# A change to a kernel

A Trainium2 kernel in Tile. Each change is traced through the code before it is run; then its result is given, and at the end why.

## The inputs

From the reference program:

~~~python
D_MODEL = 1024
BATCH = 1
SEQ = 1024
DEPTH = 1
DEC_BATCH = 1
DEC_SEQ = 32
PAST_LEN = 512
CHUNK = 64
H_A = 4
DK_A = 128
DV_A = 256
GATE_RANK = 16
GATE_TAU = 16.0
H_B = 8
HD_B = 64
BAND_CHUNKS = 8
REL_CLIP = 128
D_FF = 2816
CONV_W = 3
PLE_DIM = 256
EPS = 1e-6
QK_A = H_A * DK_A
V_A = H_A * DV_A
W_B = H_B * HD_B
REACH = BAND_CHUNKS * CHUNK
IN_SIZES = (QK_A, QK_A, V_A, V_A, GATE_RANK, W_B, W_B, W_B, D_MODEL, D_MODEL)
N_IN = sum(IN_SIZES)
kernel_name = 'hybrid_gla_chunkband_stream_step'
_drawn_inputs = setup_inputs
def setup_inputs(seed: int = 0) -> dict:
    key = jax.random.key(seed)
    ks = iter(jax.random.split(key, 32))
    nrm = lambda shape, scale: scale * jax.random.normal(next(ks), shape, jnp.float32)
    gain = lambda shape: 1.0 + nrm(shape, 0.01)
    lc = min(REACH, PAST_LEN)
    return {
        'x_prompt': nrm((BATCH, SEQ, D_MODEL), 1.0),
        'x_sample': nrm((DEC_BATCH, DEC_SEQ, D_MODEL), 1.0),
        'cache_attn_k': nrm((DEPTH, DEC_BATCH, lc, H_B, HD_B), 1.0),
        'cache_attn_v': nrm((DEPTH, DEC_BATCH, lc, H_B, HD_B), 1.0),
        'state_gla': nrm((DEPTH, DEC_BATCH, H_A, DK_A, DV_A), 1.0),
        'state_conv': nrm((DEPTH, DEC_BATCH, CONV_W - 1, D_FF), 1.0),
        'p_prompt': nrm((DEPTH, BATCH, SEQ, PLE_DIM), 1.0),
        'p_sample': nrm((DEPTH, DEC_BATCH, DEC_SEQ, PLE_DIM), 1.0),
        'g_pre_mix': gain((DEPTH, D_MODEL)),
        'w_in': nrm((DEPTH, D_MODEL, N_IN), D_MODEL ** -0.5),
        'w_a2': nrm((DEPTH, GATE_RANK, QK_A), GATE_RANK ** -0.5),
        'b_a2': nrm((DEPTH, QK_A), 0.1),
        'g_gla': gain((DEPTH, V_A)),
        'rel_bias': nrm((DEPTH, H_B, 2 * REL_CLIP + 1), 0.1),
        'w_br_a': nrm((DEPTH, V_A, D_MODEL), V_A ** -0.5),
        'w_br_b': nrm((DEPTH, W_B, D_MODEL), W_B ** -0.5),
        'w_out': nrm((DEPTH, D_MODEL, D_MODEL), D_MODEL ** -0.5),
        'g_post_mix': gain((DEPTH, D_MODEL)),
        'g_pre_ffn': gain((DEPTH, D_MODEL)),
        'w_up': nrm((DEPTH, D_MODEL, 2 * D_FF), D_MODEL ** -0.5),
        'conv_w': nrm((DEPTH, CONV_W, D_FF), CONV_W ** -0.5),
        'conv_b': nrm((DEPTH, D_FF), 0.02),
        'w_down': nrm((DEPTH, D_FF, D_MODEL), D_FF ** -0.5),
        'g_post_ffn': gain((DEPTH, D_MODEL)),
        'g_pre_ple': gain((DEPTH, D_MODEL)),
        'w_ple_gate': nrm((DEPTH, D_MODEL, D_MODEL), D_MODEL ** -0.5),
        'w_ple': nrm((DEPTH, PLE_DIM, D_MODEL), PLE_DIM ** -0.5),
        'g_post_ple': gain((DEPTH, D_MODEL)),
    }
def setup_inputs(seed=0):
    import zlib
    import numpy as np
    out = dict(_drawn_inputs(seed))
    spreads = {}
    factors = {'g_pre_mix': 3.649,
     'g_gla': 36.903,
     'rel_bias': 19.592,
     'g_post_mix': 35.787,
     'g_pre_ffn': 32.343,
     'conv_b': 21.021,
     'g_post_ffn': 196.482,
     'g_pre_ple': 193.336,
     'g_post_ple': 200.0,
     'cache_attn_k': 8.0,
     'cache_attn_v': 8.0,
     'state_conv': 4.205}
    for name, (base, spread) in spreads.items():
        noise = np.random.default_rng([zlib.crc32(name.encode()), seed]).standard_normal(out[name].shape)
        drawn = base * np.exp(spread * noise) if base else spread * noise
        out[name] = __import__('jax').numpy.asarray(drawn.astype(out[name].dtype))
    for name, factor in factors.items():
        out[name] = (out[name] * factor).astype(out[name].dtype)
    return out
~~~

## The kernel

This version passes the check below. Parts that the changes do not touch are left out, as marked.

~~~python
import contextlib
import itertools
import numpy as np
import concourse.bass as bass
import concourse.bacc as bacc
import concourse.tile as tile
from concourse import mybir
from concourse.bass_utils import run_bass_kernel_spmd
from concourse.masks import make_identity
F32 = mybir.dt.float32
F32R = mybir.dt.float32r
U8 = mybir.dt.uint8
AF = mybir.ActivationFunctionType
ALU = mybir.AluOpType
P = 128
D = 1024
KT = 8
NP = 1024
NS = 32
T = NP + NS
CHUNKS = ((0, 352), (352, 704), (704, 1056))
NC = len(CHUNKS)
# ... lines 23 to 45 left out
GA_DENSE = 4
# ... lines 47 to 87 left out
WS_ENG = (0, 0, 0, 0)
# ... lines 89 to 98 left out
def emit(tc, a):
    nc = tc.nc
    ve, ac, po, pe, dma = nc.vector, nc.scalar, nc.gpsimd, nc.tensor, nc.sync
# ... lines 102 to 106 left out
    def pool(name, bufs=1, side="left"):
        return tc.alloc_tile_pool(name=name, bufs=bufs, side=side, reuse_waits="tile")
    def tl(p, shape, dt=F32, tag=None, bufs=None):
        tag = tag or nm("t")
        kw = {} if bufs is None else {"bufs": bufs}
        return p.tile(list(shape), dt, name=nm(tag), tag=tag, **kw)
    psum = tc.alloc_tile_pool(name="psum", bufs=1, space=bass.MemoryType.PSUM, reuse_waits="tile")
    banks = [6, 2, 0]
    dram = tc.alloc_tile_pool(name="dram", bufs=1, space=bass.MemoryType.DRAM)
    def low(n):
        return tc.high_priority(offset=-n) if n else contextlib.nullcontext()
    def hp_if(f):
        return tc.high_priority() if f else contextlib.nullcontext()
    def repsum(spec):
        nonlocal psum
        psum.release()
        psum = tc.alloc_tile_pool(name=nm("psum"), bufs=1, space=bass.MemoryType.PSUM, reuse_waits="tile")
        banks[:] = spec
    def ps_mm():
        return tl(psum, [P, 512], tag="mm", bufs=banks[0])
    def ps_two():
        return tl(psum, [P, 2, 512], tag="two", bufs=banks[2])
    def ps_one():
        return tl(psum, [P, 512], tag="one", bufs=banks[1])
    cst = pool("cst")
    wp = pool("wp")
    ev = pool("ev0")
    evb = [4]
    def evt():
        return tl(ev, [P, T], tag="ev", bufs=evb[0])
# ... lines 137 to 148 left out
    def chunk(c):
        return slice(*CHUNKS[c])
# ... lines 151 to 159 left out
    def weights(src, eng=po, parts=1):
        raw = tl(wp, [P, KT, P], tag="raw", bufs=2)
        n = KT // parts
        for i in range(0, KT, n):
            dma.dma_start(raw[:, i : i + n], src[:, i : i + n])
        n = min(n, KT // 2)
        hi, lo = [], []
        with tc.high_priority():
            for i in range(0, KT, n):
                if i % (KT // 2) == 0:
                    hi.append(tl(wp, [P, KT // 2, P], F32R, tag="whi", bufs=4))
                    lo.append(tl(wp, [P, KT // 2, P], F32R, tag="wlo", bufs=4))
                b, d = slice(i, i + n), slice(i % 4, i % 4 + n)
                ac.activation(hi[-1][:, d], raw[:, b], AF.Copy)
                eng.tensor_tensor(lo[-1][:, d], raw[:, b], hi[-1][:, d], op=ALU.subtract)
        return hi, lo
# ... lines 176 to 186 left out
    def product(ps, hi, lo, blocks, xh, xl, first=True, last=True):
        n = len(blocks)
        for i, (b, kt) in enumerate(blocks):
            h, l = hi[b // 4][:, b % 4], lo[b // 4][:, b % 4]
            pe.matmul(ps, h, xh(kt), start=(first and i == 0), stop=False)
            pe.matmul(ps, h, xl(kt), start=False, stop=False)
            pe.matmul(ps, l, xh(kt), start=False, stop=(last and i == n - 1))
    def split_hi_lo(hi, lo, src):
        ac.activation(hi, src, AF.Copy)
        ve.tensor_tensor(lo, src, hi, op=ALU.subtract)
# ... lines 197 to 200 left out
        ps = ps_one()[:, :n]
# ... lines 202 to 215 left out
        ac.activation(y0, y0, AF.Exp, scale=-0.5)
        ve.tensor_tensor(t, y0, y0, op=ALU.mult)
        ve.scalar_tensor_tensor(t, t, -0.5, ps, op0=ALU.mult, op1=ALU.mult)
        ve.scalar_tensor_tensor(out, t, 1.5, y0, op0=ALU.add, op1=ALU.mult)
    def sum_squares(acc, i, src, eps_term, tmp, add=ve):
# ... lines 221 to 230 left out
    HT, HC = T // 2, T // 4
    one, two = slice(0, HT), slice(HT, T)
    HK = KT // 2
    up1, up2 = slice(0, HK), slice(HK, KT)
    def v2(t):
        return t.rearrange("p (j c) -> p j c", j=2)
    def ps_pair():
        return tl(psum, [P, 2, 512], tag="two", bufs=banks[2])
# ... lines 239 to 259 left out
    for kt in range(2):
        ac.dma_start(pin[:, kt, chunk(0)], a["p"][kt, :, chunk(0)])
    log_exp()
    def raw_load(src, parts=1):
        raw = tl(wp, [P, KT, P], tag="raw", bufs=2)
# ... lines 265 to 268 left out
    def raw_split(raw, p=wp, eng=ve, n=KT // 2, names=("whi", "wlo"), bufs=4):
        hi, lo = [], []
# ... lines 271 to 281 left out
        for kt in range(2):
# ... lines 283 to 288 left out
        for kt in range(2):
# ... lines 290 to 318 left out
        for j, ps in enumerate(ys[h.start][1]):
            ac.activation(y[:, j * HC : (j + 1) * HC], ps, AF.Ln)
        ac.activation(y, y, AF.Exp, scale=-0.5)
# ... lines 322 to 324 left out
        ve.tensor_tensor(t, y, y, op=ALU.mult)
        for j, ps in enumerate(parts):
            s = slice(j * HC, (j + 1) * HC)
            ve.scalar_tensor_tensor(t[:, s], t[:, s], -0.5, ps, op0=ALU.mult, op1=ALU.mult)
        ve.scalar_tensor_tensor(rs, t, 1.5, y, op0=ALU.add, op1=ALU.mult)
# ... lines 330 to 345 left out
        ve.tensor_tensor(l, raws[n], h, op=ALU.subtract)
# ... lines 347 to 365 left out
    S = {0: [lambda: p_split(1)], 2: [lambda: x_square(one, 0)], 3: [lambda: p_split(2), lambda: x_square(one, 1)],
# ... lines 367 to 374 left out
    for g, (n, c) in enumerate(PLE):
        s = chunk(c)
        hi, lo = wple[n // 4]
        ps = ps_mm()[:, : s.stop - s.start]
# ... lines 379 to 392 left out
    def plain_half(n, h, hook=lambda k: None):
        hi, lo = wfirst[n + 2]
# ... lines 395 to 402 left out
        for j, ps in enumerate(pss):
# ... lines 404 to 414 left out
        for j, ps in enumerate(pss):
# ... lines 416 to 494 left out
    d_ga = tl(dram, [8, P, T], tag="d_ga")
# ... lines 496 to 498 left out
    def in_strassen(n1, n2, f, d1, d2, gain=None):
        raw = early.pop("raw", None)
# ... lines 501 to 504 left out
        a11, a12, a21, a22 = raw[0][:, up1], raw[0][:, up2], raw[1][:, up1], raw[1][:, up2]
# ... lines 506 to 528 left out
        p1 = v2(tl(dq, [P, HT], tag="p1", bufs=1))
        q = v2(tl(dq, [P, HT], tag="c22", bufs=1))
        X = ps_pair()
# ... lines 532 to 538 left out
        s1 = plus(a21, a22, ALU.add)
        s2 = plus(s1, a11, ALU.subtract)
# ... lines 541 to 543 left out
        ve.tensor_tensor(c12, p1, Y_, op=ALU.add)
# ... lines 545 to 547 left out
        ve.tensor_tensor(q, p1, Z_, op=ALU.add)
# ... lines 549 to 551 left out
        s3 = plus(a11, a21, ALU.subtract)
        mul(Y, weight(s3), "t3", False, True)
        ve.tensor_tensor(c22, q, Y_, op=ALU.add)
        s4 = plus(a12, s2, ALU.subtract)
        mul(Z, weight(s4), "b22", False, True)
        ve.tensor_tensor(c12, c12, Z_, op=ALU.add)
# ... lines 558 to 562 left out
        ve.tensor_tensor(c21, p1, Y_, op=ALU.add)
# ... lines 564 to 581 left out
    def project(n, evac):
        hi, lo = weights(a["w_in"][n])
# ... lines 584 to 596 left out
    d_tb = tl(dram, [8, P, T], tag="d_tb")
# ... lines 598 to 603 left out
    B, HA, X, R, S = {}, {}, {}, {}, {}
# ... lines 605 to 652 left out
    tiles = gate_tiles[:1] + [t for hp in (1, 2, 3) for t in band_tiles(hp)] + head_tiles(0) + gate_tiles[1:2]
# ... lines 654 to 657 left out
    units = [(i, c) for i in range(FIRST) for c in range(NC)]
    units += [(FIRST + n, c) for n, c in ((0, 0), (1, 0), (0, 1), (1, 1), (0, 2), (1, 2))]
    fill = {"raw": {}, "w": {}, "at": 0, "load": 0, "split": 0, "now": None, "done": []}
    def load_tile():
        i = fill["load"]
        if i < len(tiles):
            fill["raw"][i] = tl(wp, [P, KT, P], tag="raw", bufs=2)
            dma.dma_start(fill["raw"][i], a["w_in" if i < FIRST else "w_br_b"][tiles[i][0]])
            fill["load"] += 1
    def split_tile():
        i = fill["split"]
        if i < fill["load"]:
            for half in range(2):
                split_half(half)
    def split_half(half):
        i = fill["split"]
        if i < fill["load"]:
            raw = fill["raw"][i][:, up2 if half else up1]
            h, l = [tl(wp, [P, HK, P], F32R, tag=t, bufs=4) for t in ("whi", "wlo")]
            split_hi_lo(h, l, raw)
# ... lines 678 to 682 left out
    def gate_rows(n2):
        for n in (2 * n2, 2 * n2 + 1):
            GB[n] = tl(bo, [P, T], tag=f"gb{n}") if n2 else evt()
            dma.dma_start(GB[n], d_gb[n])
    def times_gate(n, s, last):
        def evac(ps):
            ve.tensor_tensor(GB[n][:, s], ps, GB[n][:, s], op=ALU.mult)
            if last:
                dma.dma_start(d_tb[n], GB[n])
        return evac
    def unit_parts(i, c):
        hi, lo = fill["w"][i]
        s = chunk(c)
        if i < FIRST:
            jobs = [(KT, 0, xh, xl, lambda ps: tiles[i][1](ps, s))]
        else:
            jobs = [(KT // 2, n, OB["h"], OB["l"], times_gate(2 * tiles[i][0] + n, s, c == NC - 1)) for n in range(2)]
        at = 0
        for cnt, n, h, l, evac in jobs:
            ps = (ps_one if (i, c, n) == (FIRST + 1, NC - 1, 0) else ps_mm)()[:, : s.stop - s.start]
            for k in range(cnt):
                b = 4 * n + k
                wh, wl = hi[b // 4][:, b % 4], lo[b // 4][:, b % 4]
# ... lines 706 to 708 left out
                at += 1
                if k == cnt - 1:
                    fill["done"].append(lambda ps=ps, evac=evac: evac(ps))
                if at % 3 == 0:
                    yield
        yield
    def piece():
        if fill["now"] is None:
            if fill["at"] == len(units):
                return
            fill["now"] = unit_parts(*units[fill["at"]]), 0
        parts, n = fill["now"]
        next(parts)
        fill["now"] = (parts, n + 1) if n < 2 else None
        if n == 0:
            i, c = units[fill["at"]]
# ... lines 725 to 728 left out
        if n == 2:
            fill["at"] += 1
# ... lines 731 to 734 left out
    def band_constants():
        raw = tl(bp, [P, 640], tag="s", bufs=3)[:80, :512]
        mf = tl(bp, [P, 7, 64], tag="mf")
        po.memset(raw, 0.0)
# ... lines 739 to 743 left out
        for c in range(2):
            for l in range(7):
                yield
                m = 1 << l
                po.memset(mf[:, l], 1.0)
                v = mf[:, l].rearrange("p (n m) -> p n m", m=m)
                pat = [[-2 * m, 64 // m], [0, m]]
                po.affine_select(out=v, in_=v, pattern=pat, compare_op=ALU.is_ge, fill=0.0, base=(c - 1) * m, channel_multiplier=1)
                pat = [[2 * m, 64 // m], [0, m]]
                po.affine_select(out=v, in_=v, pattern=pat, compare_op=ALU.is_ge, fill=0.0, base=(2 - c) * m - 1, channel_multiplier=-1)
# ... lines 754 to 756 left out
    def band_loads(hp):
        d = B.setdefault(hp, {})
        d["kc"] = tl(bp, [P, 512], tag="kc")
        dma.dma_start(d["kc"], a["cache_k"][hp])
        d["cv"] = tl(bp, [P, 4, P], tag="cv")
        dma.dma_start(d["cv"], a["cache_v"][hp])
    def prepare(g):
        hp, hd = divmod(g, 2)
        d = B[hp]
        r = slice(64 * hd, 64 * hd + 64)
        o = slice(64 - 64 * hd, 128 - 64 * hd)
        if hd == 0:
            band_loads(hp)
        qs, kh, kl = [tl(bp, [P, w], F32R, tag=f"{x}{hd}") for x, w in (("qs", T), ("kh", T + 512), ("kl", T + 512))]
        vs = tl(bp, [P, 13, P], F32R, tag=f"vs{hd}")
        bias = tl(bp, [P, NS + 640], tag="bias", bufs=2)
        dma.dma_start(bias, a["rel"][2 * hp + hd])
        po.memset(bias[64:128, NS : NS + 64], NEG)
        po.memset(bias[0:64, NS + 576 : NS + 640], NEG)
        d[hd] = qs, kh, kl, vs, bias
        parts = [(slice(0, HT), d["k"][:, one]), (slice(HT, T), d["k"][:, two]), (slice(T, T + 512), d["kc"])]
# ... lines 778 to 793 left out
        ve.tensor_tensor(qs[o, one], d["q"][r, one], qs[r, one], op=ALU.subtract)
        dma.dma_start(kl[o].bitcast(F32), kl[r].bitcast(F32))
        yield
        ps = ps_one()
        for j in range(8):
            pe.transpose(ps[:, 64 * j : 64 * j + 64], d["v"][r, j * P : (j + 1) * P], ident[r, r])
        src = ps.rearrange("p (j f) -> p j f", f=64)
        ac.activation(vs[:, 0:8, r], src, AF.Copy)
        ve.tensor_tensor(qs[o, two], d["q"][r, two], qs[r, two], op=ALU.subtract)
        ve.tensor_tensor(vs[:, 0:8, o], src, vs[:, 0:8, r], op=ALU.subtract)
        yield
        ps = ps_one()
# ... lines 806 to 812 left out
    def band_head(hp, hd):
        r = slice(64 * hd, 64 * hd + 64)
        o = slice(64 - 64 * hd, 128 - 64 * hd)
        d = B.setdefault(hp, {})
        d["exp"] = []
        def probs(q0, nq, k0, w, b0):
            qs, kh, kl, vs, bias = d[hd]
# ... lines 820 to 823 left out
            for i in range(h):
                ks = slice(k0 + i * wh, k0 + (i + 1) * wh)
# ... lines 826 to 832 left out
            d["exp"].append(lambda: ac.activation(s, s, AF.Exp, scale=-1.0, bias=sm[:nq], accum_out=d["sums"][hd][:nq, q0 // P : q0 // P + 1]))
            return s
        def transposed(parts, nq, out):
# ... lines 836 to 838 left out
            tv = tp[: parts[0][2], : len(parts) * nq].rearrange("p (b q) -> p b q", q=nq)
            ac.activation(out[0], tv, AF.Copy)
            ve.tensor_tensor(out[1], tv, out[0], op=ALU.subtract)
# ... lines 842 to 845 left out
        def pair(t):
# ... lines 847 to 849 left out
            at = {(k, j): 2 * i + j for i, k in enumerate(both) for j in range(2)}
            at[use[1][-1], 1] = 9 if full else 2 * len(both) + 1
            if full:
                at[use[0][0], 0] = 8
            got = {}
            def first(j):
                w = len(use[j]) * P
                got[j] = probs((2 * t + j) * P, P, use[j][0] * P, w, 640 - w)
            def second(j):
                if j == 0:
                    for x in "hl":
                        got[x] = tl(bp, [P, 10, P], F32R, tag="pt", bufs=3)
                ks = both if full or j == 0 else list(use[1])
                a0 = at[ks[0], j]
                transposed([(got[j], (k - use[j][0]) * P, P) for k in ks], P, [got[x][:, a0 : a0 + 2 * len(ks) - 1 : 2] for x in "hl"])
                if j == 1 and full:
                    transposed([(got[0], 0, P), (got[1], 4 * P, P)], P, [got[x][:, 8:10] for x in "hl"])
            def third():
                vs = d[hd][3]
                ps = ps_one()
                work = [(k, 0, 2) for k in both] + [(k, j, j + 1) for j in range(2) for k in use[j] if k not in both]
                for i, (k, j0, j1) in enumerate(work):
                    a0 = at[k, j0]
                    for x in "hl":
                        pe.matmul(ps[:, j0 * P : j1 * P], vs[:, k], got[x][:, a0 : a0 + j1 - j0],
                                  start=(i == 0 and x == "h"), stop=(i == len(work) - 1 and x == "l"))
                gather(ps, 256, d["ob"][r, 256 * t : 256 * t + 256])
            return [(lambda: first(0), lambda: second(0), None), (lambda: first(1), lambda: second(1), third)]
        def sample():
            got = {}
            def first():
                got["s"] = probs(NP, NS, NP, 512 + NS, -NS)
            def second():
                p = got["p"] = tl(bp, [P, 10, P], F32R, tag="pt", bufs=3)
                transposed([(got["s"], NS + b * P, P) for b in range(4)], NS, [p[:, :4, x : x + NS] for x in (0, NS)])
                transposed([(got["s"], 0, NS)], NS, [p[:NS, 4:5, x : x + NS] for x in (0, NS)])
            def third():
                vs = d[hd][3]
                ps = ps_one()
                for k in range(5):
                    n = P if k < 4 else NS
                    pe.matmul(ps[:, : 2 * NS], vs[:n, 8 + k], got["p"][:n, k, : 2 * NS], start=(k == 0), stop=(k == 4))
                t = tl(bp, [P, 256], tag="ot", bufs=2)[r, : 2 * NS]
                ac.activation(t, ps[o, : 2 * NS], AF.Copy)
                ve.tensor_tensor(t, ps[r, : 2 * NS], t, op=ALU.add)
# ... lines 895 to 900 stand in the diff
        for t in d["sums"]:
            po.memset(t, 1.0)
    def band_end(hp):
        d = B[hp]
        for hd in range(2):
            ve.reciprocal(d["sums"][hd], d["sums"][hd])
        dma.dma_start(d_ob[hp], d["ob"])
        yield
        ps = ps_one()
        for hd in range(2):
            pe.transpose(ps[:9, hd * P : hd * P + P], d["sums"][hd], ident)
        inv = tl(bp, [P, 256], tag="ot", bufs=2)[:9]
        ac.activation(inv, ps[:9, : 2 * P], AF.Copy)
        dma.dma_start(d_inv[hp].rearrange("h (n q) -> n h q", q=P), inv.rearrange("n (h q) -> n h q", q=P))
        yield
    def decays(h):
        g = HA[h]
        b = ub = tl(gp, [P, T], tag="b", bufs=1) if h else evt()
        alr = (tl(ev, [P, T], F32R, tag="ev", bufs=evb[0]) if h else tl(bp, [P, T], F32R, tag="qs0"))[:80]
        ua = evt() if h else tl(bp, [P, T + 512], tag="kh0")[:, :T]
        po.dma_start(alr, d_alr)
        yield
        for c in range(NC):
            s = chunk(c)
# ... lines 925 to 929 left out
        ac.activation(ua, ua, AF.Exp, scale=-1.0)
        yield
        ac.activation(ua, ua, AF.Ln, bias=1.0)
        yield
        for n in range(9):
            s = slice(n * P, min(T, n * P + P))
# ... lines 936 to 957 left out
        bo, ps = blocks(both[:, 1], 1), g["ps"]
# ... lines 959 to 972 left out
    B[0] = {x: evt() for x in "kqv"}
    for i, x in enumerate("qkv"):
        dma.dma_start(B[0][x], d_b0[i])
    for x in "kv":
        dma.dma_start(a[f"o_{x}p"][0], B[0][x][:, 512:NP])
        dma.dma_start(a[f"o_{x}s"][0], B[0][x][:, NP:])
# ... lines 979 to 985 left out
    for i in range(18):
        if i >= 8:
            next(steps, None)
        flush()
        piece()
    WORK = [w for hp in range(4) for hd in range(2) for w in band_head(hp, hd)]
    NW = len(WORK) // 8
    end, made = iter(()), band_constants()
    for i in range(len(WORK) + SK + 1):
        g, j = divmod(i, NW)
        hp, hd = divmod(g, 2)
        if g < 8:
            if j == 0:
                if hd == 0:
                    band_sums(hp)
                steps = prepare(g + 1) if g < 7 else decays(0)
            if j == 3 and hd == 0:
                B[hp]["ob"] = evt()
            WORK[i][0]()
            B[hp]["exp"].pop()()
# ... lines 1006 to 1011 stand in the diff
            WORK[n][2]()
        if SK <= i < len(WORK) + SK:
            WORK[i - SK][1]()
        flush()
        if i % 2 or g == 8:
            piece()
        next(end, None)
        if n >= 0 and n % (2 * NW) == 2 * NW - 1:
            end = band_end(n // (2 * NW))
            next(end)
    flush()
    while fill["now"]:
        piece()
        flush()
    next(end)
    bp.release()
    repsum((2, 6, 0))
    d_oa = tl(dram, [8, P, T], tag="d_oa")
    gp = pool("gp")
    SEGS = [(0, 256), (256, 256), (512, 256), (768, 288)]
# ... lines 1032 to 1034 left out
    for t in scores:
        po.memset(t, 0.0)
    po.memset(scores_s, 0.0)
# ... lines 1038 to 1044 left out
        ps = ps_one()
# ... lines 1046 to 1050 left out
    def seg(u):
        h, s = divmod(u, 4)
# ... lines 1053 to 1056 left out
    def differences(u, ls):
        g, h, s, t0, nt = seg(u)
        b = g["b"]
        if ls[0] == 1:
            X[u] = tl(gp, [P, 8, 288], tag="x", bufs=2)
        x = X[u]
        for l in ls:
            m, w = 1 << l, level_width(l, nt)
            bv = b[:, 0, t0 : t0 + w]
            at, ref = [bass.AP(bv.tensor, bv.offset + o, [bv.ap[0], [2 * m, w // (2 * m)], [T + e, 2], [d, m]]) for o, e, d in ((0, m, 1), (m - 1, 0, 0))]
            ve.tensor_tensor(x[:, l - 1, :w].rearrange("p (n h m) -> p n h m", h=2, m=m), at, ref, op=ALU.subtract)
    def exponentials(u, ls):
        g, h, s, t0, nt = seg(u)
        x = X[u]
        for l in ls:
# ... lines 1072 to 1077 left out
            if l == 6:
                for o in range(0, 256, 64):
                    later, n = o // 64 % 2, (t0 + o) // P
                    d = (o + P) % 256 if later else o
                    ac.activation(x[:, 5, d : d + 64], g["b"][:, 0, t0 + o : t0 + o + 64], AF.Exp, scale=(-1.0 if later else 1.0) / TAU,
                                  bias=g["refs"][:, 9 + 8 * later + n : 10 + 8 * later + n])
# ... lines 1084 to 1088 left out
    def factors(u, ls):
        g, h, s, t0, nt = seg(u)
        x = X[u]
# ... lines 1092 to 1096 left out
                    ve.tensor_tensor(x[:, 6:8, 256:nt], x[:, 6:8, 256:nt], g["ps"][:, : 2 * NS].rearrange("p (a j) -> p a j", a=2), op=ALU.mult)
# ... lines 1098 to 1106 left out
    def level_bank(u, l):
        return R[u]["lo" if l < 4 else "hi"][:, 128 * (l % 4) : 128 * (l % 4) + 128]
    def level_start(u):
        g, h, s, t0, nt = seg(u)
        r = R.setdefault(u, {})
        r.update({"dg": ps_one(), "lo": ps_one(), "hi": ps_one()})
# ... lines 1113 to 1122 left out
    def level_products(u, between):
        g, h, s, t0, nt = seg(u)
        x = X[u]
# ... lines 1126 to 1146 left out
        ps = ps_one()[:, :P]
# ... lines 1148 to 1150 left out
    def key_turns(u):
# ... lines 1152 to 1154 left out
        for n, o, w in r["ns"]:
            pe.transpose(kp[:w, o : o + P], X[u][:, 6, o : o + w], ident)
    def key_copies(u):
        r = R[u]
        kt = r["kt"] = tl(gp, [P, 2, P], tag="kt", bufs=1)
        ac.activation(kt, r["kp"][:, :256].rearrange("p (c t) -> p c t", t=P), AF.Copy)
# ... lines 1161 to 1184 left out
    def updates(u):
# ... lines 1186 to 1188 left out
        for i in range(2):
            pe.matmul(up[:, 256 * i : 256 * i + 256], r["kt"][:, i], g["vt"][:, r["ns"][i][0]], start=True, stop=True)
# ... lines 1191 to 1203 left out
    def outputs(u):
        g, h, s, t0, nt = seg(u)
        r, x = R[u], X[u]
        ps = r["o"] = ps_one()
# ... lines 1208 to 1220 left out
    def rows(h, t0, nt):
        return slice(2 * h, 2 * h + 2), slice(None), slice(t0, t0 + nt)
# ... lines 1223 to 1236 left out
    def squares_a(u):
        r = R[u]
        parts = parts_of(u)
        v = r["sums"] = tl(gp, [P, 3], tag="sums", bufs=2)
        t = r["t"] = tl(gp, [P, 3, 256], tag="ot", bufs=1)
        if len(parts) > 2:
            po.memset(v, 1.0)
        for w, i, ps in parts:
# ... lines 1245 to 1247 left out
    def roots(u):
# ... lines 1249 to 1251 left out
        ac.activation(y, r["sums"][:, :n], AF.Ln)
        ac.activation(y, y, AF.Exp, scale=-0.5)
        v, rs = r["sums"][:, :n], tl(gp, [P, 3], tag="rs", bufs=2)[:, :n]
        ve.scalar_tensor_tensor(v, y, -0.5, v, op0=ALU.mult, op1=ALU.mult)
        ve.tensor_tensor(v, v, y, op=ALU.mult)
        ve.scalar_tensor_tensor(rs, v, 1.5, y, op0=ALU.add, op1=ALU.mult)
# ... lines 1258 to 1260 left out
        for w, i, ps in parts_of(u):
# ... lines 1262 to 1264 left out
        ps = r["ot"] = ps_one()
# ... lines 1266 to 1272 left out
    def results(u):
        g, h, s, t0, nt = seg(u)
        r = R.pop(u)
        X.pop(u)
# ... lines 1277 to 1280 left out
        dma.dma_start(d_oa[rows(h, t0, nt)].rearrange("j p t -> p j t"), o[:, :, :nt])
    HD = FT // 2
    d_ws = tl(dram, [4, 4, P, HD * P], tag="d_ws")
# ... lines 1284 to 1286 left out
    def weight_sum(i, m, at):
        x, y = WSUMS[i]
        po.dma_start(d_ws[i, m, 0:1, 0:1], at)
        po.dma_start(d_ws[i, m], x[m])
        po.dma_start(d_ws[i, m], y[m], accum_op=ALU.add)
# ... lines 1292 to 1298 left out
    next(chain)
    next(chain)
# ... lines 1301 to 1307 left out
    for f in chain:
        pass
# ... lines 1310 to 1315 left out
    while fill["at"] < 3 * 15 + 1:
        piece()
        flush()
    def branch_rows():
        both = tl(gp, [P, 5 * T // 2], tag="kq", bufs=2)[:, : 2 * T].rearrange("p (i t) -> p i t", i=2)
        OB["t"] = [both[:, 0], both[:, 1], evt(), evt()]
        r = tl(gp, [P, 9, 256], tag="vt", bufs=2).rearrange("p n v -> p (n v)")
        for k, t in enumerate(OB["t"]):
            dma.dma_start(t, d_ob[k])
            rb = r[:, k % 2 * T : k % 2 * T + T]
            for hd in range(2):
                dma.dma_start(rb[64 * hd : 64 * hd + 64], d_inv[k, hd, :T].partition_broadcast(64))
            yield
            ve.tensor_tensor(t, t, rb, op=ALU.mult)
    def branch_split(c):
        for k, t in enumerate(OB["t"]):
            h, l, t = OB["h"][:, k, chunk(c)], OB["l"][:, k, chunk(c)], t[:, chunk(c)]
# ... lines 1333 to 1337 left out
    need = [fill["at"] + n / 30 for n in range(82, 82 * 12 + 1, 82)]
    need += [3 * FIRST - (3 * FIRST - need[-1]) * n / 3 for n in (2, 1)]
    level_start(0)
    for u in range(16):
        h, s = divmod(u, 4)
        if s == 0:
            if h == 3:
                rows_times = branch_rows()
                next(rows_times, None)
# ... lines 1347 to 1351 left out
        weight_sum(h, s, X[u][0:1, 0, 0:1])
# ... lines 1353 to 1355 left out
        if s == 3:
            next(chain, None)
        def states():
# ... lines 1359 to 1363 left out
            if s == 3:
                next(chain, None)
# ... lines 1366 to 1392 left out
        if s == 3:
            next(chain, None)
# ... lines 1395 to 1409 left out
        if u >= 12:
            next(rows_times, None)
        flush()
        n = (5, 4, 2, 0)[s]
        steps_of(lambda: next(chain, None), n - n // 2)
# ... lines 1415 to 1417 left out
        steps_of(lambda: next(chain, None), n // 2)
        piece()
        if u == 14:
            while fill["at"] < 3 * FIRST:
                piece()
                flush()
            xp.release()
            key_copies(15)
            bo = pool("bo", side="right")
            for x in "hl":
                OB[x] = tl(bo, [P, 4, T], F32R, tag="b" + x)
            branch_split(0)
            split_tile()
            load_tile()
            gate_rows(1)
        roots(u)
        if u < 14 and fill["at"] + (fill["now"] or (0, 0))[1] / 3 < need[u]:
            piece()
        if u == 13:
            next(rows_times, None)
            gate_rows(0)
    flush()
    piece()
    flush()
    piece()
    flush()
    output_copies(15)
    output_turns(15)
    results(15)
    while fill["at"] < len(units):
        if fill["at"] == len(units) - 1 and fill["now"] is None:
            split_tile()
# ... lines 1450 to 1467 stand in the diff
            n = 2 * n2 + i
            g = evt()
# ... lines 1470 to 1503 stand in the diff
    zp = pool("zp", side="right")
    wo = pool("wo", side="right")
    def split_into(p, src, n, eng=ve):
        raw = tl(wp, [P, KT, P], tag="raw", bufs=2)
        dma.dma_start(raw, src)
        hi, lo = [], []
        for b in (slice(0, KT // 2), slice(KT // 2, KT)):
            hi.append(tl(p, [P, KT // 2, P], F32R, tag="ahi", bufs=n))
            lo.append(tl(p, [P, KT // 2, P], F32R, tag="alo", bufs=n))
            ac.activation(hi[-1], raw[:, b], AF.Copy)
            eng.tensor_tensor(lo[-1], raw[:, b], hi[-1], op=ALU.subtract)
        return hi, lo
    def pairs(t):
        return [t[:, k : k + 2] for k in range(0, KT, 2)]
    def newton(out, ps, tmp):
        y, t = [tl(tmp, [P, CW], tag=n, bufs=1) for n in ("y0", "y1")]
        ac.activation(y, ps, AF.Ln)
        ac.activation(y, y, AF.Exp, scale=-0.5)
        ve.tensor_tensor(t, y, y, op=ALU.mult)
        ve.scalar_tensor_tensor(t, t, -0.5, ps, op0=ALU.mult, op1=ALU.mult)
        ve.scalar_tensor_tensor(out, t, 1.5, y, op0=ALU.add, op1=ALU.mult)
    def squares(tmp, acc, i, src, later=False):
        if i == 0:
            ac.activation(acc, src, AF.Square)
            return None
        sq = tl(tmp, [P, 2, CW], tag="sq", bufs=2 if tmp is zp else 1)
        ac.activation(sq, src, AF.Square)
# ... lines 1531 to 1535 left out
        if later:
# ... lines 1537 to 1541 left out
    def norm_steps(tmp, c, z, acc, g, resid, keep, g_next, dst, spill=None, used=(CW,) * 4):
        s = chunk(c)
# ... lines 1544 to 1558 left out
        nres = 4 if tmp is zp else 2
        def load(i):
            res.append(tl(tmp, [P, 2, CW], tag="res", bufs=nres))
            dma.dma_start(res[i], both(resid, i))
        def times(i, g, r):
            if g is None:
# ... lines 1565 to 1568 left out
        for i in range(nres):
            load(i)
# ... lines 1571 to 1576 left out
        for i in range(KT // 2):
# ... lines 1578 to 1581 left out
            if len(res) < KT // 2:
                load(len(res))
            po.dma_start(both(keep, i), zs[i])
# ... lines 1585 to 1597 left out
        for i in range(KT // 2):
            times(i, g_next, rstd(s))
            if spill is not None:
                po.dma_start(both(spill, i), zs[i])
# ... lines 1602 to 1613 left out
    def norm_part(count):
        for i in range(count):
            next(norm, None)
    def out_weights(n):
        if n < KT:
            wout[n] = weights(a["w_out"][n], ve) if n < 2 else split_into(wo, a["w_out"][n], 12)
    upraw, wup = {}, {}
    def up_load(i):
        if i < len(AHEAD):
            if i % 5 < 2:
                upraw[i] = tl(wp, [P, KT, P], tag="raw", bufs=2)
# ... lines 1625 to 1627 left out
    def up_split(i, p):
        if i < len(AHEAD):
            h, l = [tl(wp, [P, HK, P], F32R, tag=t, bufs=4) for t in ("whi", "wlo")]
            split_hi_lo(h, l, upraw[i][:, p * HK : p * HK + HK])
# ... lines 1632 to 1634 left out
    for c in range(NC):
        s = chunk(c)
        z = tl(zp, [P, KT, CW], tag="z", bufs=2)
        acc = tl(zp, [P, 2, CW], tag="accz", bufs=1)
        for n in range(KT):
            hi, lo = wout[n]
            ps = ps_mm()
            product(ps[:, :CW], hi, lo, [(k, k) for k in range(KT)], lambda k: mh[:, k, s], lambda k: ml[:, k, s])
# ... lines 1643 to 1646 left out
            if c == NC - 1 and n in (3, 4):
                up_load(n - 3)
            if c == NC - 1 and n in (4, 5):
# ... lines 1650 to 1662 left out
        norm = norm_steps(zp, c, z, acc, None, a["x"], d_x1, G_PRE_FFN,
                          lambda i, s=s: [t[:, 2 * i : 2 * i + 2, s] for t in (hh, hl)], d_hn,
                          (min(CW, max(0, HT - s.start)),) * 2 + (CW,) * 2)
        if c < NC - 1:
            next(norm)
            for i in rest or ():
                pass
        else:
            norm = itertools.chain(rest, norm)
    wo.release()
    d_b = tl(dram, [7, HD, P, T // 2], tag="d_b")
    fp = pool("fp")
    GW = 2 + NP + 2 + NS
    def up_buffers(f):
        gx = tl(fp, [P, GW], tag="gx", bufs=3)
        av = tl(fp, [P, T], tag="av", bufs=3)
        po.memset(gx[:, 0:2], 0.0)
        po.tensor_copy(gx[:, NP + 2 : NP + 4], convst[:, f])
        return gx, av
    def activate(f, gx, av):
        for i in activate_steps(f, gx, av):
            pass
    def activate_steps(f, gx, av):
# ... lines 1686 to 1692 left out
        po.tensor_copy(convo[:, f, 0:2], gx[:, NP : NP + 2])
        po.tensor_copy(convo[:, f, 2:4], gx[:, GW - 2 : GW])
# ... lines 1695 to 1698 left out
        for o, g, neg in ((slice(0, HT), slice(0, HT), not top), (slice(HT, NP), slice(HT, NP), top), (slice(NP, T), slice(NP + 2, None), top)):
# ... lines 1700 to 1704 left out
        def to(x, q, **kw):
            o = d_b[q, k].rearrange("q p t -> p q t")
            po.dma_start(o, x if len(x.shape) == 3 else x.unsqueeze(1).to_broadcast([P, o.shape[1], HT]), **kw)
        both, sm = av.rearrange("p (q t) -> p q t", q=2), gc[:, :HT] if f == FT - 1 else tl(sw, [P, HT], tag="sm", bufs=1)
        ve.tensor_tensor(sm, av[:, one], av[:, two], op=ALU.add)
        if top:
            to(both, slice(0, 5, 4))
            to(sm, slice(1, 4))
        else:
            to(both, slice(5, 7))
            to(av[:, two], slice(2, 5, 2), accum_op=ALU.add)
            to(sm, slice(3, 4), accum_op=ALU.add)
    d_e = tl(dram, [len(AHEAD), P, T], tag="d_e")
    XS = {}
    def quarter_sums():
        XS["b11"] = [t[:, up1, one] for t in (hh, hl)]
        XS["b21"] = [t[:, up2, one] for t in (hh, hl)]
        XS["b22"] = [t[:, up2, two] for t in (hh, hl)]
        XS["t4"] = [t[:, up1, two] for t in (hh, hl)]
        XS["t3"] = [tl(sr, [P, HK, HT], F32R, tag="t3" + x) for x in "hl"]
        for n in ("t1", "t2"):
            XS[n] = [tl(sp, [P, HK, HT], F32R, tag=n + x, bufs=1) for x in "hl"]
        of = (("t4", HK, one), ("t1", 0, one), ("t3", 0, two), ("t2", HK, two))
        for n, r, h in of:
            for k in range(HK):
# ... lines 1730 to 1740 left out
        for k in range(HK):
            b11, b22, b12, b21 = [XS[f"t{n}"][1].bitcast(F32)[:, k] for n in range(1, 5)]
            t = dict(zip(("t1", "t3", "t2"), p1_tiles(2) + [tl(sw, [P, HT], tag="c22", bufs=1)]), t4=tl(sw, [P, HT], tag="ws", bufs=3))
            for n, x, y in (("t1", b12, b11), ("t3", b22, b12)):
# ... lines 1745 to 1757 left out
    def ahead_product(X, i, p, js=(0, 1)):
        h, l = wup[i, p]
        xh_, xl_ = [t[:, p * HK : p * HK + HK] for t in (hh, hl)]
# ... lines 1761 to 1766 left out
    def ahead_out(X, av, p, js=(0, 1)):
# ... lines 1768 to 1772 left out
    def up_ahead():
        X, av, done, at = {}, {}, [], [0]
# ... lines 1775 to 1777 left out
        def step(i, p, js, after=()):
# ... lines 1779 to 1819 left out
    def up_strassen(f):
        raw = [tl(wp, [P, KT, P], tag="raw", bufs=2), sw_raw()[:, : KT * P].rearrange("p (k c) -> p k c", c=P)]
        for r, n in zip(raw, (f, FT + f)):
            dma.dma_start(r, a["w_up"][n])
        a11, a12, a21, a22 = raw[0][:, up1], raw[0][:, up2], raw[1][:, up1], raw[1][:, up2]
# ... lines 1825 to 1847 left out
        p1 = v2(p1_tiles(1)[0])
# ... lines 1849 to 1857 left out
        if not ahead:
            X = ps_pair()
# ... lines 1860 to 1862 left out
        s1 = plus(a21, a22, ALU.add, WS_ENG[0])
        s2 = plus(s1, a11, ALU.subtract, WS_ENG[1])
        if f == FT - 1:
# ... lines 1866 to 1871 left out
            s3 = plus(a11, a21, ALU.subtract, WS_ENG[2])
# ... lines 1873 to 1875 left out
            V, U = ps_pair(), ps_pair()
            V_, U_ = V[:, :, :HC], U[:, :, :HC]
            W = ps_pair()
# ... lines 1879 to 1896 left out
        ve.tensor_tensor(c12, p1, Y_, op=ALU.add)
# ... lines 1898 to 1902 left out
        ve.tensor_tensor(q, p1, Z_, op=ALU.add)
# ... lines 1904 to 1906 left out
        s3 = plus(a11, a21, ALU.subtract, WS_ENG[2])
# ... lines 1908 to 1911 left out
        ve.tensor_tensor(c12, c12, Z_, op=ALU.add)
        mul(Y, weight(a22, WL_ENG[6]), "t4", False, True)
        ve.tensor_tensor(c21, p1, Y_, op=ALU.add)
# ... lines 1915 to 1925 left out
    sx = pool("sx")
# ... lines 1927 to 1933 left out
    WSRC = (quarter_of(0, 0), d_ws[1], d_ws[2], quarter_of(1, 1), quarter_of(0, 1), d_ws[0], d_ws[3])
# ... lines 1935 to 1957 left out
    def row_split(p, i):
# ... lines 1959 to 1961 left out
        at = (6 * p + i) % 9
# ... lines 1963 to 1965 left out
    def gate_ahead(n):
        raw = []
        def load():
# ... lines 1969 to 1977 left out
    def w_load(u):
        if u < NU:
            src = WSRC[u // 4][u % 4].rearrange("p (k c) -> p k c", c=P)
# ... lines 1981 to 2000 left out
    X = {}
    z = None
    def down_out(p, m):
        ps = X[m][:, :, :HC]
# ... lines 2005 to 2013 left out
    def square_sum(acc, i, src, later=False):
# ... lines 2015 to 2033 left out
        ve.tensor_tensor(l, acc, h, op=ALU.subtract)
        return h, l
    def spare_sums(ms, h, l):
        W = 132
# ... lines 2038 to 2052 left out
    def inverse(out, parts, load=True):
# ... lines 2054 to 2059 left out
        for ps, s in parts:
            ac.activation(like(y, ps, s), ps, AF.Ln)
        ac.activation(y, y, AF.Exp, scale=-0.5)
# ... lines 2063 to 2072 left out
    def norm_rows(s, rs, acc):
        zs, res = pairs_of(s), []
        def load(i):
# ... lines 2076 to 2125 left out
    def norm_second():
# ... lines 2127 to 2137 left out
        def tail(j, hl):
            parts = own_sums(*hl)
            r2, vs = tl(np_, [P, HC], tag="r2", bufs=1), []
# ... lines 2141 to 2143 left out
        hl = yield from head(0)
# ... lines 2145 to 2150 left out
        hl = yield from more
# ... lines 2152 to 2179 left out
    def gate_weights(n):
        src = d_gate[n].rearrange("p (x k c) -> p x k c", x=2, c=P)
# ... lines 2182 to 2210 left out
    for u in range(NU):
# ... lines 2212 to 2214 left out
        for q in range(3):
            h, l = wsp.pop((u, q))
            for k in range(KS[q], KS[q + 1]):
                wh, wl = h[:, k - KS[q]], l[:, k - KS[q]]
                xh_, xl_ = [t[:, k % 2] for t in rows[p, k // 2]]
# ... lines 2220 to 2301 left out
    ag, sums = {}, {}
    def last_total(c):
        sums[c] = total(ag[c])
    def last_sum(c):
        sums[c] = own_sums(*sums[c])
# ... lines 2307 to 2310 left out
        sums[c] = rs
# ... lines 2312 to 2328 left out
        ve.tensor_tensor(zz, t, g, op=ALU.mult)
# ... lines 2330 to 2336 left out
        ve.tensor_tensor(zz, t, g, op=ALU.mult)
# ... lines 2338 to 2368 left out
    after, vs = None, []
    tg = {}
    parts = [(0, n, j) for n in range(KT) for j in range(2)] + [(c, n, 0) for c in (1, 2) for n in range(KT)]
    for at, (c, n, j) in enumerate(parts):
# ... lines 2373 to 2391 left out
        ps = ps_mm()[:, :HC]
# ... lines 2393 to 2395 left out
        later = after() if after else None
        after = None
# ... lines 2398 to 2421 left out
        if c or j:
            if c < 2:
                after = lambda x=(c, n, tg[c], sg): gated_row(*x)
            else:
                after = lambda x=(n, tg[c], sg): gated(*x)
    log_exp()
    ps = ps_one()[:, :HC]
# ... lines 2429 to 2436 left out
    sums[2] = rs
# ... lines 2438 to 2457 left out
def kernel(**inputs):
# ... lines 2459 to 2471 left out
    arr["w_br_a"] = _slabs(i["w_br_a"][0], tiles8)
# ... lines 2473 to 2486 left out
    at = np.concatenate([np.arange(512, 512 + NS), np.arange(640)])
    at = np.clip(512 + np.arange(P)[:, None] - at[None, :], -128, 128) + 128
# ... lines 2489 to 2516 left out
~~~

## The check

Each version is built for the chip and then run in the instruction-level simulator with its race detector on. The run must end, and the outputs must be finite and agree with the reference within bounds. A version can fail by a data race, a semaphore race, a deadlock, NaN or inf, wrong values, a read of memory that it has not written, or a refusal by the build. The simulator fills memory that was never written with NaN and refuses most reads of bytes that still belong to an earlier tile. Tile gives a tile its slot at its first write; tiles of one tag take their slots in the order in which the code first writes them, while other ready work may be reordered; a deadlock over slots is found when the kernel is built.

## Change 1, to the kernel above

~~~diff
--- before.py
+++ after.py
@@ -895,6 +895,16 @@
                 ve.tensor_tensor(d["ob"][r, NP:], t[:, :NS], t[:, NS:], op=ALU.add)
             return [(first, second, third)]
         return [w for t in range(4) for w in pair(t)] + sample()
+    d_wa = tl(dram, [HK, P, 4, HK * P], tag="d_wa")
+    def branch_quarter(i, j, m):
+        return a["w_br_a"][4 * i + m, :, HK * j : HK * j + HK].rearrange("p k c -> p (k c)")
+    def branch_sum(n, at):
+        i, m = divmod(n, HK)
+        x, y = (((1, 0), (1, 1)), (0, (0, 0)), (1, (0, 1)), ((0, 0), (1, 0)))[i]
+        o = d_wa[m, :, i]
+        po.dma_start(o[0:1, 0:1], at)
+        po.dma_start(o, d_wa[m, :, x] if isinstance(x, int) else branch_quarter(*x, m))
+        po.dma_start(o, branch_quarter(*y, m), accum_op=ALU.add)
     def band_sums(hp):
         d = B[hp]
         d["sums"] = [tl(bp, [P, 9], tag="sums", bufs=4) for hd in range(2)]
@@ -1006,6 +1016,10 @@
             next(steps, None)
             if j % 3 == 2:
                 next(made, None)
+            if j % 4 == 3:
+                n = 2 * g + j // 4
+                if n < 4 * HK:
+                    branch_sum(n, B[hp]["sums"][hd][0:1, 0:1])
         piece()
         n = i - SK - 1
         if n >= 0 and WORK[n][2]:
@@ -1450,18 +1464,22 @@
         piece()
         flush()
     order.__exit__(None, None, None)
-    repsum((3, 1, 2))
+    repsum((0, 0, 4))
     gp.release()
     gc.release()
     op = pool("op")
     oa = [[tl(op, [P, T], F32R, tag=f"oa{kt}{x}") for x in "hl"] for kt in range(KT)]
-    def rows_split(kts):
-        for kt in kts:
-            t = evt()
-            for c in ((None,) if kt < 6 else range(NC)):
-                s = slice(0, T) if c is None else chunk(c)
-                dma.dma_start(t[:, s], d_oa[kt, :, s])
-                split_hi_lo(oa[kt][0][:, s], oa[kt][1][:, s], t[:, s])
+    tq = pool("tq")
+    XO = {n: [[tl(tq, [P, HT], F32R, tag=f"{n}{k}{x}") for x in "hl"] for k in range(HK)] for n in ("t1", "t2")}
+    XO |= {n: [[t[:, h] for t in oa[r + k]] for k in range(HK)] for n, r, h in (("b11", 0, one), ("b21", HK, one), ("b22", HK, two), ("t4", 0, two))}
+    sx = pool("sx")
+    def raw_row(k):
+        return oa[k][1].bitcast(F32)
+    for k in range(HK):
+        for r in (k, HK + k):
+            dma.dma_start(raw_row(r), d_oa[r])
+    def split_both(n, k, t):
+        split_hi_lo(*XO[n][k], t)
     def branch_b(n2):
         hi, lo = fill["w"].pop(FIRST + 2) if n2 == 2 else weights(a["w_br_b"][n2])
         for i in range(2):
@@ -1470,34 +1488,158 @@
             dma.dma_start(g, d_gb[n])
             for c in range(NC):
                 s = chunk(c)
-                ps = ps_mm()[:, : s.stop - s.start]
+                ps = ps_pair()[:, 0, : s.stop - s.start]
                 product(ps, hi, lo, [(4 * i + k, k) for k in range(4)], lambda k: OB["h"][:, k, s], lambda k: OB["l"][:, k, s])
                 ve.tensor_tensor(g[:, s], ps, g[:, s], op=ALU.mult)
             dma.dma_start(d_tb[n], g)
+    sums = {}
+    def first_sums(k):
+        r = raw_row(k)
+        sums[k] = tl(sx, [P, HT], tag="n", bufs=4)
+        ve.tensor_tensor(sums[k], r[:, one], r[:, two], op=ALU.subtract)
+        split_both("t1", k, sums[k])
+        split_both("b11", k, r[:, one])
+    def second_sums(k):
+        ve.scalar_tensor_tensor(sums[k], sums[k], -1.0, raw_row(HK + k)[:, two], op0=ALU.mult, op1=ALU.subtract)
+        split_both("t2", k, sums[k])
+    def third_sums(k):
+        r1, r2 = raw_row(k), raw_row(HK + k)
+        t3 = tl(sx, [P, HT], tag="t", bufs=1)
+        ve.tensor_tensor(t3, r2[:, two], r1[:, two], op=ALU.subtract)
+        split_both("t3", k, t3)
+        ve.scalar_tensor_tensor(sums[k], sums[k], -1.0, r2[:, one], op0=ALU.mult, op1=ALU.subtract)
+        split_hi_lo(*oa[HK + k], r2)
+        split_both("t4", k, sums[k])
     branch_b(2)
-    rows_split(range(0, 3))
+    for k in range(HK):
+        first_sums(k)
     branch_b(3)
-    rows_split(range(3, 8))
     bo.release()
+    tr = pool("tr", side="right")
+    XO["t3"] = [[tl(tr, [P, HT], F32R, tag=f"t3{k}{x}") for x in "hl"] for k in range(HK)]
+    for k in range(HK):
+        second_sums(k)
+    for k in range(HK):
+        third_sums(k)
+    BK = [ps_pair() for i in range(4)]
+    mh = ml = mp = None
+    def branch_weights(m):
+        raw = tl(wp, [P, KT, P], tag="raw", bufs=2)
+        dma.dma_start(raw, a["w_br_a"][m])
+        yield from (raw[:, up1], raw[:, up2])
+    def branch_half(t):
+        h, l = [tl(wp, [P, HK, P], F32R, tag=x, bufs=4) for x in ("whi", "wlo")]
+        with tc.high_priority():
+            split_hi_lo(h, l, t)
+        return h, l
+    def branch_raws(m):
+        w = {}
+        for names, src in ((("a11", "a12"), a["w_br_a"][m]), (("s0", "s1"), d_wa[m, :, 0:2]), (("s3", "s2"), d_wa[m, :, 2:4]), (("a22",), a["w_br_a"][HK + m, :, up2])):
+            raw = tl(wp, [P, KT, P], tag="raw", bufs=2)
+            n = len(names)
+            dma.dma_start(raw[:, : HK * n].rearrange("p (i k) c -> p i (k c)", i=n) if n > 1 and names[0] != "a11" else raw[:, : HK * n], src)
+            for i in range(n):
+                w[names[i]] = raw[:, HK * i : HK * i + HK]
+                yield w
+    def branch_product(X, w, n, first, last):
+        h, l = branch_half(w)
+        for j in range(2):
+            s = slice(j * HC, (j + 1) * HC)
+            for k in range(HK):
+                xh_, xl_ = [t[:, s] for t in XO[n][k]]
+                o = X[:, j, :HC]
+                pe.matmul(o, h[:, k], xh_, start=(first and k == 0), stop=False, skip_group_check=True)
+                pe.matmul(o, h[:, k], xl_, start=False, stop=False, skip_group_check=True)
+                pe.matmul(o, l[:, k], xh_, start=False, stop=(last and k == HK - 1), skip_group_check=True)
+    def half_tile():
+        return tl(sx, [P, HT], tag="n", bufs=4)
+    class Pair:
+        pass
+    def pair_start(m):
+        q = Pair()
+        q.m, q.x, q.v, q.w = m, BK[3 * (m % 2)], BK[1], BK[2]
+        q.raw = {}
+        q.load = branch_raws(m)
+        q.g = [evt() for i in range(2)]
+        for i in range(2):
+            dma.dma_start(q.g[i], d_ga[m + HK * i])
+            if m + HK * i >= GA_DENSE:
+                ac.activation(q.g[i], q.g[i], AF.Sigmoid)
+        branch_product(q.x, pair_raw(q, "a11"), "b11", True, False)
+        q.p1 = half_tile()
+        ac.activation(v2(q.p1), q.x[:, :, :HC], AF.Copy)
+        return q
+    def pair_raw(q, n):
+        while n not in q.raw:
+            q.raw = next(q.load)
+        return q.raw[n]
+    def gated_part(q, i, h, x, sign):
+        o = v2(q.g[i][:, h])
+        if sign < 0:
+            ve.scalar_tensor_tensor(o, x, -1.0, o, op0=ALU.mult, op1=ALU.mult)
+        else:
+            ve.tensor_tensor(o, x, o, op=ALU.mult)
+    def pair_rest(q, after):
+        X, V, W = [t[:, :, :HC] for t in (q.x, q.v, q.w)]
+        branch_product(q.v, pair_raw(q, "s0"), "t1", True, False)
+        v0 = half_tile()
+        ac.activation(v2(v0), V, AF.Copy)
+        branch_product(q.x, pair_raw(q, "s1"), "t2", False, False)
+        s1 = half_tile()
+        ac.activation(v2(s1), X, AF.Copy)
+        branch_product(q.v, pair_raw(q, "s3"), "b22", False, True)
+        ve.tensor_tensor(v2(s1), V, v2(s1), op=ALU.add)
+        gated_part(q, 0, two, v2(s1), 1)
+        branch_product(q.x, pair_raw(q, "s2"), "t3", False, False)
+        ve.tensor_tensor(v2(v0), X, v2(v0), op=ALU.add)
+        gated_part(q, 1, two, v2(v0), -1)
+        branch_product(q.w, pair_raw(q, "a12"), "b21", True, True)
+        ve.tensor_tensor(v2(q.p1), W, v2(q.p1), op=ALU.add)
+        gated_part(q, 0, one, v2(q.p1), 1)
+        later = after()
+        branch_product(q.x, pair_raw(q, "a22"), "t4", False, True)
+        gated_part(q, 1, one, X, -1)
+        return later
+    def add_rows(q):
+        for i in range(2):
+            po.dma_start(d_tb[q.m + HK * i], q.g[i], accum_op=ALU.add)
+    q = pair_start(0)
+    for m in range(HK):
+        after = (lambda: pair_start(m + 1)) if m + 1 < HK else (lambda: None)
+        if m + 1 == HK:
+            tv = [evt() for i in range(2)]
+            for i in range(2):
+                dma.dma_start(tv[i], d_tb[m + HK * i])
+        following = pair_rest(q, after)
+        if m + 1 < HK:
+            add_rows(q)
+            q = following
+    tr.release()
+    sx.release()
+    tq.release()
     mp = pool("mp", side="right")
     mh = tl(mp, [P, KT, T], F32R, tag="mh")
     ml = tl(mp, [P, KT, T], F32R, tag="ml")
-    for n in range(KT):
-        hi, lo = weights(a["w_br_a"][n])
-        g, t = evt(), evt()
-        dma.dma_start(g, d_ga[n])
-        dma.dma_start(t, d_tb[n])
-        if n >= GA_DENSE:
-            ac.activation(g, g, AF.Sigmoid)
-        for c in range(NC):
-            s = chunk(c)
-            ps = ps_mm()[:, : s.stop - s.start]
-            product(ps, hi, lo, [(k, k) for k in range(KT)], lambda k: oa[k][0][:, s], lambda k: oa[k][1][:, s])
-            ve.tensor_tensor(g[:, s], ps, g[:, s], op=ALU.mult)
-            ve.tensor_tensor(g[:, s], g[:, s], t[:, s], op=ALU.add)
-            split_hi_lo(mh[:, n, s], ml[:, n, s], g[:, s])
+    def mix_load(c):
+        s = chunk(c)
+        for k in (0, 1, 2, 4, 5, 6):
+            dma.dma_start(ml[:, k, s].bitcast(F32), d_tb[k, :, s])
+    def mix_split(k, c):
+        s = chunk(c)
+        split_hi_lo(mh[:, k, s], ml[:, k, s], ml[:, k, s].bitcast(F32))
+    def mix_last(c):
+        s = chunk(c)
+        for i in range(2):
+            ve.tensor_tensor(q.g[i][:, s], q.g[i][:, s], tv[i][:, s], op=ALU.add)
+            split_hi_lo(mh[:, q.m + HK * i, s], ml[:, q.m + HK * i, s], q.g[i][:, s])
+    for c in range(NC):
+        mix_load(c)
+        for k in (0, 1, 2, 4, 5, 6):
+            mix_split(k, c)
+        mix_last(c)
     op.release()
     ev.release()
+    repsum((3, 1, 2))
     d_x1 = tl(dram, [8, P, T], tag="d_x1")
     d_hn = tl(dram, [8, P, T], tag="d_hn")
     hh, hl = mh, ml
~~~

### Trace

**1. Hunks in order.**
- Band section: adds DRAM tile `d_wa` [4, 128, 4, 512], `branch_quarter` and `branch_sum` (three gpsimd DMAs each).
- Band loop: calls `branch_sum` where `j % 4 == 3`, with a `sums` element as `at`.
- PSUM: `repsum((0, 0, 4))`. Pools `tq`, `sx` and `tr` are new; raw rows of `d_oa` land in the `oa` lo tiles.
- `branch_b` takes `ps_pair()[:, 0]`.
- Branch A becomes seven half-size products per `m`, on four fixed PSUM pairs `BK`, gated in `q.g` and added into `d_tb`.
- `mh`/`ml` are filled from `d_tb`; `repsum((3, 1, 2))` moves after `ev.release()`.

**2. Are all sixteen weight sums made, in order?** `pair` returns two items and four pairs plus `sample` give nine, so `NW` = 9. `j` = 3 and 7 give `n = 2 * g` and `2 * g + 1`; g = 0 gives 0, 1, g = 3 gives 6, 7, g = 7 gives 14, 15. With `i, m = divmod(n, 4)`, i = 1 starts at n = 4, after all of i = 0. Its source `d_wa[m, :, 0]` was written by n = m, and i = 2 reads index 1 from n = 4 + m. `n` is reassigned by `n = i - SK - 1` before its later use. All covered.

**3. Is `at` written, and are the three DMAs ordered?** `band_sums(hp)` runs at `j == 0`, `hd == 0`, with `po.memset(t, 1.0)`, so element [0, 0] exists at j = 3. The three writes of `o` overlap. The Trainium skill, on DMA, says one queue does not order a write with a later accumulate; a completion wait is needed. `d_wa` is a tile of the `dram` pool, so its accesses are tracked and Tile places those waits. Accumulation is issued from `po`, the software path that it requires, and both sides are F32 [128, 512].

**4. Do the products make the right result?** Index 0 is A21+A22, 1 adds A11, 2 adds A12, 3 is A11+A21. `first_sums`: t1 = b11−b12. `second_sums`: t2 = −t1−b22 = b12−b11−b22. `third_sums`: t3 = b22−b12, t4 = −t2−b21 = b11−b12+b22−b21.
- X: a11·b11, + s1·t2 (u2), + s2·t3 (u3), + a22·t4.
- V: s0·t1, then + s3·b22.

The load list names `("s3", "s2")` for indices 2, 3, so s3 is the full sum and s2 is A11+A21. c12 = V + u2. Taking its b22 terms: full sum, minus (A11+A21+A22), leaves A12; b12 gets −(A21+A22)+(A11+A21+A22) = A11. Right. u3 + s0·t1 has b22: −(A11+A21+A22)+(A11+A21) = −A22, and b12: −A21, so it is −c22; `gated_part(q, 1, two, ..., -1)` restores the sign. u3 + a22·t4: b21 gives −A22, b22 cancels, b11 gives A11−(A11+A21+A22)+A22 = −A21; sign −1 again. c11 = p1 + a12·b21. All four quarters agree.

**5. Do the in-place rows lose data?** `raw_row(k)` is the lo tile viewed as F32. `split_both("b11", ...)` overwrites only columns `one` of rows 0–3, after t1 read them. `r1[:, two]` is read for t3 before the t4 split writes there. `r2[:, one]` and `r2[:, two]` are read before `split_hi_lo(*oa[HK + k], r2)`. In the split, ScalarE copies into hi first, then VectorE writes lo over its own source at equal addresses, so the overlap is exact rather than partial. The final lo bytes are written as F32R before any matmul.

**6. PSUM.** Four [128, 2, 512] F32 tiles take 2 banks each: all eight. `branch_b` rotates through them; `BK` follows. First writes go BK0 (m = 0, a11), BK1 (s0), BK2 (a12), BK3 (`pair_start(1)`), the code's order. For m = 2, `3 * (m % 2)` returns to BK0, last read by m = 0's `gated_part(q, 1, one, X, -1)`, which precedes it. Half j sits in its own bank and `start` falls only on its first matmul, so no `first_mm` clears another open sum. PSUM is read mid-group, with `skip_group_check=True` on every `branch_product` matmul; the skill's PSUM page says that hardware allows a synchronised partial read, and Tile serialises the accesses of two engines to one bank of a tile. Each VectorE instruction has at most one PSUM tensor input. `ps_mm` and `ps_one` are not called until banks are (3, 1, 2).

**7. Can `raw` (2 slots) lock up?** For m = 0: A (a11, a12) takes one slot, B (s0, s1) the other; C (s3, s2) waits for B's splits. a12 is split, then `pair_start(1)` loads A' into A's slot; D (a22) takes C's. B' then waits for D's single split. Each wait is on work earlier in the code. Keys appear as the generator yields the same dict, so "a12" is already held when s0 is fetched. Destinations match: [128, 2, 512] for sums, [128, 4, 128] for a22.

**8. Other slots.** Tag `n` has 4: four `sums`, all last read in `third_sums`, then p1, v0 and s1, three live in code order, all last read before the next p1 is written. If `ev` has four slots, it holds two `g` of m and two of m+1, and m+2's wait for `add_rows(q)` of m. With four, at m = 3 `tv` takes the pair freed by m = 2. No cycle.

**9. Who writes `d_tb` rows?** 0–3 from `times_gate`, 4–7 from `branch_b(2)` and `branch_b(3)`; m = 0..2 then accumulate rows m and 4+m. `mix_load` reads 0, 1, 2, 4, 5, 6, and `tv` holds 3 and 7; `q` stays the m = 3 pair, since the loop rebinds it only below. Gate indices 4 to 7 get Sigmoid, as `GA_DENSE` asks.

**10. Space and pool order.** Releases go `tr`, `sx`, `tq`, `op`, `ev`, innermost first on each side. `op` 67584, `tq` 33792, `sx` 10560, the visible part of `bo` 42240 and visible `wp` tags 24576 make 178752 bytes per partition. With `ev` at four slots, 16896, that is 195648 of about 212992. The constants and any later value of `evb` are left out, so the total cannot be closed; six slots would still leave 8896. This remains the main open point.

**11. Weighing.** No printed line yields a race, stale read or wrong sign. The riskiest new access is the chained accumulate in `d_wa` read back by `branch_raws`, closed by `d_wa` being a tracked tile with all sums issued in the band loop. A build refusal over space is the residual risk. The forecast is a pass.

Verdict before the run: it passes the check (chance of passing: 77 in 100).

### Result

The version passed the check.

## Why change 1 passed

A near version produced NaN or inf:

~~~text
NonfiniteError: d_wa_411_3253 has 65536 nan elements, 50%
~~~

From that version to this one:

~~~diff
--- before.py
+++ after.py
@@ -1017,6 +1017,6 @@
             if j % 3 == 2:
                 next(made, None)
-            if j % 4 == 3 and g:
-                n = 2 * (g - 1) + j // 4
+            if j % 4 == 3:
+                n = 2 * g + j // 4
                 if n < 4 * HK:
                     branch_sum(n, B[hp]["sums"][hd][0:1, 0:1])
~~~

The place most easily broken is the coverage of `d_wa`. `branch_raws` reads `d_wa[m, :, 0:2]` and `d_wa[m, :, 2:4]` for m = 0 to 3, so all 4 × `HK` = 16 sums must have been issued. `pair` gives two entries for each t and `sample` one, so `NW` = 9 and `j % 4 == 3` holds at j = 3 and 7. With `n = 2 * g + j // 4`, g = 0 to 7 gives n = 0 to 15. `if n < 4 * HK` drops none.

The near version skips g = 0 and uses `2 * (g - 1)`, so n stops at 13. n = 14 and 15 are i = 3 with m = 2 and 3, so `d_wa[2, :, 3]` and `d_wa[3, :, 3]` stay unwritten.

The message fits exactly: `d_wa[m, :, 2:4]` holds 128 × 2 × 512 = 131072 elements, and one missing index is 65536, 50%. Likely the m = 2 read is reported, since it comes first; the message does not name m.

The deciding rule comes from the check, the code and the message: each index read must first be written, since unwritten memory is NaN in the simulator. The chained order also holds: index 0 for m is issued at n = m, index 1 at 4 + m, index 2 at 8 + m.

The trace in hindsight. Step 2 decided it: it ran g = 0, 3 and 7 to n = 15; n = 14 and 15 are the sums that the near version misses. Step 7's naming of which `raw` slot A' and D receive is a guess: C's last split, s2, comes before a12's, so A' may take C's slot; the absence of a cycle does not depend on it. Step 10 rested on left-out lines for constants and `evb`; the pass settles that the build found space, and that it found no slot deadlock. Step 3's order of the three writes rests on Tile tracking `d_wa`; the simulator's race detector raised nothing, and a chip run is not run.

To carry over. When partial results are produced a few per trip inside another loop and read later by index, run the index formula at the first and last trips and compare its maximum with the number of entries read, above all where a trip is skipped or an offset is subtracted.
